# A change to a kernel

A Trainium2 kernel in raw Bass. Each change is traced through the code before it is run; then its result is given, and at the end why.

## The inputs

From the reference program:

~~~python
D_MODEL = 1024
BATCH = 1
SEQ = 512
DEPTH = 2
N_A_LAYERS = DEPTH // 2
N_B_LAYERS = DEPTH - N_A_LAYERS
CONV_WIDTH = 31
FOX_HEADS = 16
FOX_HEAD_DIM = D_MODEL // FOX_HEADS
MEM_LEN = 256
MEM_HEADS = 4
MEM_HEAD_DIM = D_MODEL // MEM_HEADS
D_FF = 4 * D_MODEL
Q_BLOCK = 128
RMS_EPS = 1e-6
LN_EPS = 1e-5
N_MIXERS = 2
N_HEADS = 16
HEAD_DIM = D_MODEL // N_HEADS
CONV_WIDTH_2 = 3
BRANCHES = ((128, 1), (512, 4), (2048, 16))
NUM_BUCKETS = 32
MAX_DISTANCE = 2048
D_FF_2 = ((8 * D_MODEL // 3 + 255) // 256) * 256
EPS = 1e-6
NEG_INF = -1e30
_drawn_inputs = setup_inputs
def setup_inputs(seed=0):
    out = dict(first_inputs(seed))
    for name, value in second_inputs(seed + 1).items():
        if name != "x":
            out[name + "_2"] = value
    return out
def setup_inputs(seed=0):
    import zlib
    import numpy as np
    out = dict(_drawn_inputs(seed))
    spreads = {}
    factors = {'norm_mem_g': 8.0,
     'norm_memsrc_g': 6.78,
     'conv_pw1_b': 4.607,
     'conv_ln_b': 5.295,
     'kv_norm_g': 3.771,
     'rel_bias_2': 3.053}
    for name, (base, spread) in spreads.items():
        noise = np.random.default_rng([zlib.crc32(name.encode()), seed]).standard_normal(out[name].shape)
        drawn = base * np.exp(spread * noise) if base else spread * noise
        out[name] = __import__('jax').numpy.asarray(drawn.astype(out[name].dtype))
    for name, factor in factors.items():
        out[name] = (out[name] * factor).astype(out[name].dtype)
    return out
~~~

## The kernel

This version passes the check below. Parts that the changes do not touch are left out, as marked.

~~~python
from contextlib import ExitStack, contextmanager
import numpy as np
import concourse.bass as bass
from concourse import mybir
P = 128
F32 = mybir.dt.float32
F32R = mybir.dt.float32r
ALU = mybir.AluOpType
ACT = mybir.ActivationFunctionType
AX_X = mybir.AxisListType.X
D = 1024
S = 512
DC = D // P
# ... lines 14 to 18 left out
TAPS = 31
# ... lines 20 to 29 left out
HEADS, HEAD_DIM = 16, 64
MEM_HEADS, MEM_HEAD_DIM = 4, 256
# ... lines 32 to 35 left out
EVEN, ODD = 0, 1
PAIRS = HEADS // 2
SCORED = (0, 2, 3, 1)
# ... lines 39 to 49 left out
GCOLS = 640
# ... lines 51 to 67 left out
PARTIAL_SUMS = (1, 2, 0, 0)
# ... lines 69 to 85 left out
        c.update(part_hi=n, part_lo=n)
    if last:
        c.update(part_hi=n)
# ... lines 89 to 93 left out
VECTORS = {}
def vector_rows():
    rows, at = [], 0
# ... lines 97 to 124 left out
    def at(self, name, more=0):
        v = max(self.count.get(name, 0) + more, 0)
        return v if self.index is None else v + self.index * self.per.get(name, 0)
# ... lines 128 to 136 left out
        before = dict(self.count)
# ... lines 138 to 149 left out
def group_counts(kind, tiles, columns=False, reprep=None, early=None, **_):
# ... lines 151 to 175 left out
def schedule(b, e):
    step, psum_read, t_ready, part_lo = "step", "psum_read", "t_ready", "part_lo"
# ... lines 178 to 181 left out
    def groups(kind, src, rhs, dst=None, first=False, tiles=4, g=0, n=1, c0=None, **kw):
# ... lines 183 to 186 left out
    def normed(kind, src, rhs, dst=None, n=1, **kw):
# ... lines 188 to 192 left out
        groups(kind, src, rhs, dst, n=n - 1, g=1, **kw)
    def add(src, rhs, gain=None, tiles=4, fresh=True, bias=None, row0=0, split=True,
            last=False, twice=None, after=None, since=0):
# ... lines 196 to 234 left out
    def swiglu(layer, next_gain, last=False):
        src, down = f"glu2{layer}", f"down2{layer}"
# ... lines 237 to 245 left out
    def glu(g, gate, value, kind="glu", **kw):
        do("group", group_counts(kind, 4), kind, "pw1", g, "h", None, False, 4, at=g, units=(gate, value), **kw)
    pair_taps = [(p, k) for p in range(4) for k in range(0 if p < DVE_PAIRS else PE_TAPS, TAPS)]
    def taps(n):
        while n and pair_taps:
# ... lines 251 to 254 left out
            done = PARTIAL_SUMS[p] if k + m == TAPS else 0
            do("conv", dict(step=2 * m + done), p, k, m)
    do("prologue", PROLOGUE)
    for half in range(2):
# ... lines 259 to 328 left out
    groups("proj", "fox_wq", "h", "q", first=True, scale=HEAD_DIM ** -0.5)
    groups("proj", "fox_wq", "h", "q", g=1, scale=HEAD_DIM ** -0.5, ahead=WO_AHEAD, early="fox")
    do("attend", attention_counts("fox"), "fox")
    add("fox_wo", "q", gain=gain("norm_mem_g", 1), fresh=False, after="fox")
# ... lines 333 to 341 left out
    normed("proj", "dil_q", "h", "q", scale=HEAD_DIM ** -0.5)
    groups("proj", "dil_q", "h", "q", g=1, scale=HEAD_DIM ** -0.5, columns=True)
    groups("rows", "dil_v", "h", "v", n=2, rows=TB)
    groups("proj", "dil_k", "h", "k")
    groups("proj", "dil_k", "h", "k", g=1, ahead=WO_AHEAD, early="dil")
    do("attend", attention_counts("dil"), "dil")
    add("dil_out", "q", gain=gain("ffn_norm_2", 1), fresh=False, after="dil")
# ... lines 349 to 353 left out
def build_in(nc, A, out, ctx):
    def sem(name):
        return ctx.enter_context(nc.semaphore(name))
    KB = 1024
# ... lines 358 to 362 left out
    def at(name, shape, dt, offset):
        return nc.alloc_sbuf_tensor_at(name, shape, dt, offset=offset)
# ... lines 365 to 367 left out
    R_A0, R_A1, R_T = region(32 * KB), region(32 * KB), region(8 * KB)
    x = at("x", [P, DC, S], F32, R_X)
    h_hi, h_lo = at("h_hi", [P, DC, S], F32R, R_H), at("h_lo", [P, DC, S], F32R, R_H + 16 * KB)
    mid_hi, mid_lo = at("mid_hi", [P, DC, S], F32R, R_MID), at("mid_lo", [P, DC, S], F32R, R_MID + 16 * KB)
    stage = at("stage", [P, SLOTS, 2, COLS], F32, R_ST)
    w_hi = at("w_hi", [P, SLOTS, 2, COLS], F32R, R_W)
# ... lines 374 to 379 stand in the diff
    rstd, acc = at("rstd", [P, S], F32, R_RSTD), at("acc", [P, S], F32, R_ACC)
    sum_hi, sum_lo = at("sum_hi", [P, S], F32R, R_RSTD), at("sum_lo", [P, S], F32R, R_ACC)
    ident, ones_r = at("ident", [P, P], F32, region(512)), at("ones", [P, P], F32R, region(512))
    ones = ones_r[:, :].bitcast(F32)
    mask = at("mask", [P, P], F32, region(512))
    vec = at("vec", [P, n_rows], F32, region((n_rows * 4 + 31) // 32 * 32))
    small = at("small", [P, 64], F32, region(256))
    xnat = at("xnat", [P, TB, D], F32, R_MID)
    vrow = at("vrow", [P, 4, P], F32, R_A0)
    g_tab = at("g_tab", [HEADS, GCOLS], F32, R_A1)
    g_log = at("g_log", [HEADS, GCOLS], F32, R_A1 + 3 * KB)
    onehot_sb = at("onehot_sb", [BUCKETS, GCOLS], F32, R_A1 + 6 * KB)
    relb = at("relb", [BUCKETS, HEADS], F32, R_A1 + 9 * KB)
    memn = at("memn", [P, MB, D], F32, R_A0 + 8 * KB)
    junk = at("junk", [P, D], F32, R_MID + 28 * KB)
    hm_hi = at("hm_hi", [P, DC, MEM], F32R, R_A0 + 16 * KB)
    hm_lo = at("hm_lo", [P, DC, MEM], F32R, R_A0 + 24 * KB)
    km_hi, km_lo = at("km_hi", [P, DC, MEM], F32R, R_A1), at("km_lo", [P, DC, MEM], F32R, R_A1 + 8 * KB)
    vm_hi, vm_lo = at("vm_hi", [P, MB, D], F32R, R_A1 + 16 * KB), at("vm_lo", [P, MB, D], F32R, R_A1 + 24 * KB)
    sq = at("sq", [P, DC, S], F32, R_MID)
    u_pad = at("u_pad", [P, DC, PAD + S], F32, R_MID)
    diag = at("diag", [P, PE_TAPS, 4, SUB], F32, R_MID + 17408)
    half_ident, sub_ident = at("half_ident", [P, 2 * SUB], F32, R_MID + 28 * KB), at("sub_ident", [P, SUB], F32, R_MID + 28 * KB + 256)
    conv = at("conv", [P, DC, S], F32, R_A0)
    z_pad, y2 = at("z_pad", [P, 2, 2 + S], F32, R_A1), at("y2", [P, DC, S], F32, R_A0)
    v = at("v", [P, TB, D], F32, R_MID)
    wf = at("wf", [P, DC, HEADS], F32, R_A0)
    wf_hi, wf_lo = at("wf_hi", [P, DC, P], F32R, R_A0 + 4 * KB), at("wf_lo", [P, DC, P], F32R, R_A0 + 8 * KB)
    f_t = at("f_t", [HEADS, 4, S], F32, R_A0 + 16 * KB)
    WID = 1280
    prob = [at(f"prob{i}", [P, WID], F32, R_H + start * KB) for i, start in enumerate((0, 17, 5, 22))]
    stat = at("stat", [P, 3, 4 * TB], F32, region(12 * TB * 4))
    ident_r, mask_r = at("ident_r", [P, 2, P], F32R, R_ACC), at("mask_r", [P, 2, P], F32R, R_ACC + 1024)
    pt = [[at(f"pt{eo}{i}", [P, WID], F32, start) for i, start in enumerate(starts)]
          for eo, starts in ((EVEN, (R_H + 10 * KB, R_MID + 16 * KB)), (ODD, (R_H + 27 * KB, R_MID + 21 * KB)))]
# ... lines 415 to 421 left out
    operand = {"h": (h_hi, h_lo), "mid": (mid_hi, mid_lo), "q": (q_hi, q_lo), "k": (k_hi, k_lo),
               "hm": (hm_hi, hm_lo), "km": (km_hi, km_lo), "vm": (vm_hi, vm_lo)}
    ps = ctx.enter_context(nc.psum_tensor("ps", [P, 8, S], F32))
    negc_dram = nc.dram_tensor("negc_dram", (HEADS, S), F32, kind="Internal").ap()
    g_dram = nc.dram_tensor("g_dram", (HEADS, GCOLS), F32, kind="Internal").ap()
    skew_dram = nc.dram_tensor("skew_dram", (HEADS, P * GCOLS), F32, kind="Internal").ap()
# ... lines 428 to 438 left out
    part_hi, part_lo = sem("part_hi"), sem("part_lo")
# ... lines 440 to 462 left out
    def half_rows(eo):
        return slice(eo * HEAD_DIM, (eo + 1) * HEAD_DIM)
    def eo_at(eo):
        return 0 if eo == ODD else 1
    def score_at(sb, eo, i):
        return (sb + eo, 0) if i in (3, 1) else (sb + 2 + eo, 0 if i == 2 else 3 * P)
# ... lines 469 to 479 left out
    def proj_parts(dst, lo, at, width):
        to = operand[dst][lo]
        return [(to[:, 4 * at + 2 * a:4 * at + 2 * a + 2, :], t[:, 2 * a:2 * a + 2, 0:width]) for a in range(2)]
    def kv_parts_of(dst, g, lo):
        to = operand[dst][lo]
# ... lines 485 to 492 left out
    for name, first, n in rows:
# ... lines 494 to 496 left out
        done = 0
# ... lines 498 to 511 left out
    def _(sp):
        b = Book(sp)
        def plain(w):
            def src(g, j, row0):
# ... lines 516 to 518 left out
        def pair(wa, wb, off_a=0, off_b=0):
            def src(g, j, row0):
# ... lines 521 to 525 left out
        def by_sub(w):
            def src(g, j, row0):
# ... lines 528 to 544 left out
        def group(kind, src, g, rhs, dst, fresh, tiles, row0=0, first_group=False, after=None, **_):
            nonlocal stage_at
            for j in range(tiles):
# ... lines 548 to 552 left out
                for to, frm in src_of[src](g, j, row0):
                    sp.dma_start(to, frm).then_inc(tile_loaded[slot], 16)
                if first_group and j == 0:
                    r, (frm, n) = row_loads[0]
                    sp.dma_start(r, frm).then_inc(gain_in, 16)
# ... lines 558 to 560 left out
            if first_group:
                for r, (frm, n) in row_loads[1:]:
                    sp.dma_start(r, frm).then_inc(rows_in, 16)
# ... lines 564 to 579 left out
    def _(pool):
# ... lines 581 to 589 left out
        def group(kind, src, g, rhs, dst, fresh, tiles, after=None, **_):
            for j in range(0 if after is None else 2 if after == "mem" else tiles, tiles):
# ... lines 592 to 612 left out
        def attend(kind):
            offs, widths, _keys, _pt = attention_shape(kind)
            if kind == "mem":
                for h in range(MEM_HEADS):
                    for i in range(TB - 1):
                        pool.wait_ge(summed, b.at("summed", TB * h + i + 1))
                        row, n = prob_m[h % 2][:, offs[i]:offs[i] + widths[i]], 4 * (h % 2) + i
# ... lines 620 to 625 left out
            for p in range(PAIRS):
                for eo, i in NORMED:
                    pool.wait_ge(summed, b.at("summed", 4 * p + SUMMED.index((eo, i // 2 * 2)) + 1))
                    k = 2 * (p % 2) + eo
                    row = prob[k][:, offs[i]:offs[i] + widths[i]]
                    over = stat[:, 2, TB * k + i:TB * k + i + 1].broadcast_to([P, widths[i]])
# ... lines 632 to 634 left out
        def kv(src, g, dst, unit, **_):
            group("kv", src, g, "hm", dst, False, KV["tiles"])
        schedule(b, dict(group=group, kv=kv, attend=attend))
    @block.tensor
    def _(pe):
# ... lines 640 to 645 left out
        def sums(bank, of=acc):
            pe.matmul(ps[:, bank, :], ones[:, :], of[:, :], start=True, stop=True).then_inc(pe_side, 1)
        def group(kind, src, g, rhs, dst, fresh, tiles, stats=False, rows=None, width=S, settled=False,
                  columns=False, since=0, two_norms=False, early=None,
                  layer=0, after=None, first_group=False, summed=None, units=None, free=None,
# ... lines 651 to 658 left out
            for j in range(tiles):
# ... lines 660 to 667 left out
                if early and j == 2:
# ... lines 669 to 672 left out
                    if early == "fox":
                        pe.wait_ge(consts, 3)
                    if early == "mem":
                        attention = attention_steps(4 - base)
                        attention[0](0)
                    else:
                        attention = pair_steps(early, 4 - base)
                        for i in SCORED[0:3]:
# ... lines 681 to 685 left out
                    break
                if after:
                    _scores, turn, weigh, a, heads = attention
                    if j == 0:
                        if after == "mem":
# ... lines 691 to 704 stand in the diff
                if (stats or two_norms) and j == tiles - 1:
                    pe.wait_ge(psum_read, b.at("psum_read"))
                    if stats and not first_group:
                        pe.wait_ge(step, b.at("step", 1))
                        pe.matmul(ps[:, 4 - base, :], ones_r[:, :], sum_hi[:, :], start=True, stop=False)
# ... lines 710 to 722 left out
                    pe.wait_ge(part_lo, b.at("part_lo", j + 1 - tiles - since))
                slot, _v = loaded_at(b, j)
                if first_group and j == 0:
                    pe.wait_ge(tile_hi, 1)
                    for ready, mov in ((part_hi, r_hi), (part_lo, r_lo)):
                        pe.wait_ge(ready, 1)
                        for a in range(2):
                            for n in range(4):
                                pe.matmul(ps[:, banks[n], :], w_hi[:, slot, a, n * P:(n + 1) * P], mov[:, a, :],
                                          start=a == 0 and mov is r_hi, stop=False)
# ... lines 733 to 740 left out
                for a in range(2):
                    k = 2 * j + a
                    for n in range(rows or 4):
# ... lines 744 to 750 left out
                        for m, (lhs, mov) in enumerate(passes):
                            last = pe.matmul(ps[:, banks[n], 0:width], lhs, mov, start=k == 0 and m == 0,
# ... lines 753 to 761 left out
        def last_tiles(early, banks, r_hi, r_lo, tiles):
            pe.wait_ge(tile_lo, b.at("tiles", tiles))
            for n in range(4):
                if early in ("fox", "dil") and n == 2:
                    attention[0](0, SCORED[3])
                c = slice(n * P, (n + 1) * P)
                for j in (tiles - 2, tiles - 1):
                    slot, _v = loaded_at(b, j)
                    for a in range(2):
                        k = 2 * j + a
                        for m, (part, mov) in enumerate(((w_hi, r_hi), (w_hi, r_lo), (w_lo, r_hi))):
                            last = pe.matmul(ps[:, banks[n], :], part[:, slot, a, c], mov[:, k, :],
# ... lines 774 to 776 left out
                    elif j == tiles - 1:
# ... lines 778 to 819 left out
        def kv(src, g, dst, unit, free=(), centred=False, **_):
# ... lines 821 to 870 left out
        def gates():
            bank = 4 * b.parity
# ... lines 873 to 875 left out
            for k in range(DC):
                for lhs, mov in ((wf_hi, h_hi), (wf_hi, h_lo), (wf_lo, h_hi)):
                    last = pe.matmul(ps[:, bank, :], lhs[:, k, :], mov[:, k, :], start=n == 0, stop=n == 3 * DC - 1)
                    n += 1
            last.then_inc(pe_side, 1)
        def attention_steps(sb):
            ob, a = 4 - sb, b.here()
            offs, widths, keys, pt = attention_shape("mem")
            heads, dch = MEM_HEADS, MEM_HEAD_DIM // P
            def scores(h):
                for i in range(TB):
                    if h:
                        pe.wait_ge(expd, a.at("expd", TB * (h - 1) + i + 1))
                    n = 0
                    for c in range(h * dch, h * dch + dch):
                        for lhs, mov in ((q_hi, km_hi), (q_hi, km_lo), (q_lo, km_hi)):
                            last = pe.matmul(ps[:, sb + i, 0:widths[i]], lhs[:, c, i * P:(i + 1) * P], mov[:, c, :],
                                             start=n == 0, stop=n == 3 * dch - 1)
                            n += 1
                    last.then_inc(scored, 1)
            def turn(h):
                if h:
                    pe.wait_ge(turned_lo, a.at("turned_lo", h))
                for i in range(TB):
                    if i < TB - 1:
                        pe.wait_ge(normed_p, a.at("normed", (TB - 1) * h + i + 1))
                    else:
                        pe.wait_ge(normed_last, a.at("normed_last", h + 1))
                    for j in keys(i):
                        c = pt[j][0] + i * P - pt[j][1]
                        last = pe.transpose(ps[:, ob + c // S, c % S:c % S + P],
                                            prob_m[h % 2][:, offs[i] + j * P:offs[i] + (j + 1) * P], ident[:, :])
                last.then_inc(turned, 1)
            def weigh(h):
# ... lines 910 to 912 left out
                for dc in range(dch):
                    c, n = h * dch + dc, 0
                    for j, (col, tok) in enumerate(pt):
                        for lhs, mov in ((vm_hi, pt_hi_m), (vm_hi, pt_lo_m), (vm_lo, pt_hi_m)):
                            last = pe.matmul(ps[:, ob + 2 + dc, tok:S], lhs[:, j, c * P:(c + 1) * P],
                                             mov[h % 2][:, col:col + S - tok], start=n == 0, stop=n == 3 * len(pt) - 1)
                            n += 1
                last.then_inc(weighed, 1)
            return scores, turn, weigh, a, heads
        def pair_steps(kind, sb):
            ob, a = 4 - sb, b.here()
            offs, widths, _keys, pt_cols = attention_shape(kind)
            def scores(p, i):
                if p and i == 0:
                    pe.wait_ge(shifted, a.at("shifted", 8 * (p - 1) + SHIFTED.index((EVEN, 2)) + 1))
                if p and i == 3:
# ... lines 929 to 947 stand in the diff
                for of, piece in TURNED:
                    if of != eo:
                        continue
                    if p or eo == EVEN:
                        if piece:
                            pe.wait_ge(copied_rest, a.at("copied_rest", 2 * p + eo_at(eo)))
                        else:
                            pe.wait_ge(copied_first, a.at("copied_first", 2 * p + eo_at(eo)))
                    for j in TURNED_KEYS[piece]:
                        for i in range(j, TB):
                            c = pt_cols[j][0] + i * P - pt_cols[j][1]
                            last = pe.transpose(ps[:, ob + c // S, c % S:c % S + P],
                                                prob[2 * (p % 2) + eo][:, offs[i] + j * P:offs[i] + (j + 1) * P],
                                                ident[:, :])
                    last.then_inc(turned, 1)
            def weigh(p):
# ... lines 964 to 967 left out
                for j, (col, tok) in enumerate(pt_cols):
                    for eo in (EVEN, ODD):
                        d = p * P + eo * HEAD_DIM
                        last = pe.matmul(ps[half_rows(eo), ob + 3, tok:S], v[:, j, d:d + HEAD_DIM],
                                         pt[eo][p % 2][:, col:col + S - tok], start=j == 0, stop=j == TB - 1)
                last.then_inc(weighed, 1)
            return scores, turn, weigh, a, PAIRS
        def attend(kind):
            nonlocal attention
            if kind == "mem":
                scores, turn, weigh, _a, heads = attention
                scores(1)
                pe.wait_ge(psum_read, b.at("psum_read"))
                for h in range(1, heads):
                    turn(h - 1)
                    if h >= 2:
                        weigh(h - 2)
                    if h + 1 < heads:
                        pe.wait_ge(part_lo, b.at("part_lo", h + 1 - (heads - 1)))
                        scores(h + 1)
                return
            scores, turn, weigh, _a, _pairs = attention
            for p in range(1, PAIRS):
                if p == LATE_PAIR:
                    pe.wait_ge(part_lo, b.at("part_lo"))
                for i in SCORED[0:3]:
                    scores(p, i)
# ... lines 995 to 1003 stand in the diff
            sums_bank = halves[0] + TB - 1
            def turn(i, half):
                for a in range(4):
                    last = pe.transpose(ps[:, halves[half] + i, a * P:(a + 1) * P],
                                        x[:, 4 * half + a, i * P:(i + 1) * P], ident[:, :])
                last.then_inc(pe_side, 1)
# ... lines 1010 to 1018 left out
            turn(0, 0)
            turn(1, 0)
            pe.wait_ge(squared, b.at("squared"))
            add_up(t[:, TB - 1, :], False).then_inc(pe_side, 1)
            turn(2, 0)
            pe.wait_ge(psum_read, b.at("psum_read"))
            pe.wait_ge(part_hi, b.at("part_hi"))
            turn(0, 1)
            turn(1, 1)
            pe.wait_ge(act_side, b.at("act_side", 1))
            turn(3, 0)
            turn(2, 1)
            turn(3, 1)
# ... lines 1032 to 1034 left out
    def _(act):
# ... lines 1036 to 1044 left out
        def root(bank, eps, to=rstd):
            act.activation(to[:, :], ps[:, bank, :], ACT.Sqrt, scale=1.0 / D, bias=eps_col(eps)).then_inc(act_side, 1)
# ... lines 1047 to 1050 left out
        def group(kind, src, g, rhs, dst, fresh, tiles, at=0, stats=False, rows=None, width=S, ahead=True,
                  reprep=None, two_norms=False, early=None, split_done=0, after=None, first_group=False,
# ... lines 1053 to 1062 left out
            if early in ("fox", "dil"):
                load_tables, exps, _turned, _out = pair_steps(early, 4 - 4 * b.parity)
                if early == "dil":
# ... lines 1066 to 1071 left out
            elif ahead and reprep is None and not first_group:
                split_tiles(SLOTS + split_done, tiles - 1 - split_done)
            if reprep is not None:
                for m in range(tiles):
# ... lines 1076 to 1078 left out
                    for c in (2 * m, 2 * m + 1):
                        last = act.activation(h_hi[:, c, :], x[:, c, :], ACT.Copy, scale=column(reprep + c))
# ... lines 1081 to 1088 left out
            if two_norms:
# ... lines 1090 to 1092 left out
                act.activation(rstd[:, :], rstd[:, :], ACT.Sqrt, scale=1.0 / D, bias=eps_col(RMS_EPS)).then_inc(act_side, 1)
            if kind == "glu":
                act.wait_ge(psum_read, b.at("psum_read", 1))
                for a in range(2):
                    last = act.activation(t[:, a, :], t[:, a, :], ACT.Sigmoid,
                                          bias=column(VECTORS["conv_pw1_b"] + DC + 2 * at + a))
                last.then_inc(gated, 1)
            if first_group:
                act.wait_ge(step, b.at("step", 1))
                for i in range(MB):
                    act.activation(memn[:, i, :], memn[:, i, :], ACT.Copy, scale=small[:, 2 + i:3 + i]).then_inc(rows_scaled, 1)
# ... lines 1104 to 1113 left out
            if early == "mem":
                exps, norm_last, _turned, _out = attention_steps(4 - 4 * b.parity)
                for i in range(TB):
                    exps(0, i)
                norm_last(0)
            if early in ("fox", "dil"):
                for eo, i in EXPD:
                    exps(0, eo, i)
# ... lines 1122 to 1127 stand in the diff
            elif ahead and not early:
                split_tiles(SLOTS + tiles - 1, 1)
        def kv(src, g, dst, unit, ahead=True, out_first=False, **_):
            if ahead:
                split_tiles(SLOTS, KV["tiles"] - 1)
            if out_first:
                act.wait_ge(keys_out, 64)
            act.wait_ge(tiles_used, b.at("tiles", KV["tiles"]))
            for a, to in enumerate(kv_parts_of(dst, g, 0)):
# ... lines 1137 to 1152 left out
        def rows():
            act.dma_start(memn[:, :, :], A["mem"][0].rearrange("(i p) d -> p i d", p=P)).then_inc(mem_in, 16)
        def mem_rows(before):
# ... lines 1156 to 1159 left out
            act.activation(small[:, 2:4], small[:, 0:2], ACT.Sqrt, scale=1.0 / D, bias=eps_col(RMS_EPS)).then_inc(act_side, 1)
            act.wait_ge(step, b.at("step"))
            act.dma_start(g_dram, g_tab[:, :]).then_inc(g_out, 16)
        def mem_turn(layer, half):
            for m in range(2):
                act.wait_ge(pe_side, b.at("pe_side", m + 1))
                for a in range(2):
                    c = 4 * half + 2 * m + a
                    last = act.activation(hm_hi[:, c, :], ps[:, TURN_UNIT[layer] + m, a * MEM:(a + 1) * MEM],
                                          ACT.Copy, scale=column(VECTORS["norm_memsrc_g"] + DC * layer + c))
                last.then_inc(part_hi, 1)
        def keys_out_dma(since):
            act.wait_ge(part_lo, b.at("part_lo", since))
            for n, part in enumerate(kv_parts):
                act.dma_start(keys_dram[:, 2 * D * n:2 * D * n + 2 * D], part).then_inc(keys_out, 16)
        def keys_back_dma():
            act.wait_ge(weighed, b.at("weighed"))
            act.wait_ge(keys_out, 64)
            for n, part in enumerate(kv_parts):
                act.dma_start(part, keys_dram[:, 2 * D * n:2 * D * n + 2 * D]).then_inc(keys_back, 16)
        def first_hi(gain, p):
            act.wait_ge(pe_side, p + 2)
            for a in range(2):
# ... lines 1183 to 1185 left out
                last = act.activation(h_hi[:, c, :], ps[:, 4 + c % 4, :], ACT.Copy, scale=column(gain + c))
# ... lines 1187 to 1193 left out
        def prep(gain, first, n, split, squares=True, whole=False, last=False, twice=None):
# ... lines 1195 to 1199 left out
            for m in range(n):
                p = first + m
                if not whole:
                    act.wait_ge(psum_read, b.at("psum_read", m + 1 - n))
                if split:
                    for c in (2 * p, 2 * p + 1):
                        last = act.activation(h_hi[:, c, :], x[:, c, :], ACT.Copy, scale=column(gain + c))
# ... lines 1207 to 1258 left out
        def ln_scaled():
            split_tiles(SLOTS, 1)
            for p in range(4):
                act.wait_ge(step, b.at("step", p + 1))
                for c in (2 * p, 2 * p + 1):
                    last = act.activation(conv[:, c, :], conv[:, c, :], ACT.Silu,
                                          scale=column(VECTORS["conv_ln_g"] + c), bias=column(VECTORS["conv_ln_b"] + c))
# ... lines 1266 to 1274 left out
        def gates_sum():
# ... lines 1276 to 1278 left out
            act.activation(f_t[:, 1, :], f_t[:, 1, :], ACT.Exp, scale=-1.0).then_inc(act_side, 1)
# ... lines 1280 to 1289 left out
        def attention_steps(sb):
            ob = 4 - sb
            offs, widths, _keys, _pt = attention_shape("mem")
# ... lines 1293 to 1300 left out
            def norm_last(h):
# ... lines 1302 to 1304 left out
                act.activation(row, row, ACT.Copy, scale=small[:, 24 + n:25 + n]).then_inc(normed_last, 1)
# ... lines 1306 to 1310 left out
            def out_parts(h):
                act.wait_ge(weighed, b.at("weighed", h + 1))
                to, frm = out_of("mem", h, q_hi, ob)
                act.activation(to, frm, ACT.Copy).then_inc(out_hi, 1)
            return exps, norm_last, turned_parts, out_parts
        def pair_steps(kind, sb):
            ob = 4 - sb
            offs, widths, _keys, _pt = attention_shape(kind)
            t_first = t_first_at[free_slots(b)]
            def load_tables(p):
                for eo in (EVEN, ODD):
                    k, h = 2 * (p % 2) + eo, 2 * p + eo
                    to = t_first if p < 2 else t
                    if kind == "fox":
                        src = bass.AP(negc_dram.tensor, h * S, [[0, P], [1, S]])
                    else:
                        src = bass.AP(skew_dram.tensor, h * P * GCOLS + P - 1, [[GCOLS - 1, P], [1, S]])
                    act.dma_start(to[:, k, :], src).then_inc(table_in[k], 16)
# ... lines 1329 to 1345 left out
            def out_parts(p):
# ... lines 1347 to 1349 left out
                to, frm = out_of(kind, p, q_hi, ob)
                act.activation(to, frm, ACT.Copy).then_inc(out_hi, 1)
# ... lines 1352 to 1391 left out
        def output():
# ... lines 1393 to 1397 left out
            for i in range(TB):
                act.wait_ge(pe_side, b.at("pe_side", LAST_TURNS.index((i, 1)) + 1))
                act.activation(xnat[:, i, S:2 * S], ps[:, halves[1] + i, :], ACT.Copy, scale=small[:, 4 + i:5 + i]).then_inc(gated, 1)
# ... lines 1401 to 1406 left out
    def _(dve):
        b = Book(dve)
        rstd2 = rstd[:, :].unsqueeze(1).broadcast_to([P, 2, S])
        def lo_of(to, value, hi):
            return dve.tensor_tensor(to, value, hi.bitcast(F32), ALU.subtract)
# ... lines 1412 to 1422 left out
        def group(kind, src, g, rhs, dst, fresh, tiles, at=0, stats=False, rows=None, width=S, scale=None,
# ... lines 1424 to 1449 left out
            if stats and not first_group:
                dve.wait_ge(act_side, b.at("act_side", 1))
                lo_of(sum_lo[:, :], acc[:, :], sum_hi[:, :]).then_inc(step, 1)
# ... lines 1453 to 1468 left out
            if early:
                return last_proj(banks, scale, dst)
# ... lines 1471 to 1473 left out
            for a in range(2):
                bank, here = ps[:, banks[2 * a]:banks[2 * a] + 2, :], t[:, 2 * a:2 * a + 2, :]
                if kind == "glu" and a == 1:
                    here = bank
                if kind == "add":
# ... lines 1479 to 1484 left out
                    else:
                        last = dve.tensor_tensor(x[:, cs[0]:cs[1] + 1, :], bank, x[:, cs[0]:cs[1] + 1, :], ALU.add)
                elif rows:
# ... lines 1488 to 1490 left out
                elif scale:
                    last = dve.scalar_tensor_tensor(out=here, in0=bank, scalar=scale, in1=rstd2, op0=ALU.mult,
                                                    op1=ALU.mult)
                else:
                    last = dve.tensor_tensor(here, bank, rstd2, ALU.mult)
# ... lines 1496 to 1506 left out
            if kind == "gate":
# ... lines 1508 to 1512 left out
                lo_of(mid_lo[:, cs, :], t[:, 2:4, :], mid_hi[:, cs, :]).then_inc(part_lo, 1)
            if kind in ("relu2", "bmul"):
# ... lines 1515 to 1522 left out
                    last.then_inc(t_ready, 1)
                for a in range(2):
                    here, cs = t[:, 2 * a:2 * a + 2, :], slice(4 * at + 2 * a, 4 * at + 2 * a + 2)
                    dve.wait_ge(part_hi, b.at("part_hi", a + 1))
                    lo_of(mid_lo[:, cs, :], here, mid_hi[:, cs, :]).then_inc(part_lo, 1)
# ... lines 1528 to 1533 stand in the diff
                if at == 0:
                    dve.memset(z_pad[:, :, 0:2], 0.0)
                dve.tensor_tensor(z_pad[:, :, 2:2 + S], t[:, 0:2, :], t[:, 2:4, :], ALU.mult).then_inc(step, 1)
                for k in range(3):
                    dve.wait_ge(step, b.at("step", k + 1))
                    for a in range(2):
                        c = 2 * at + a
                        w = column(VECTORS["conv_kernel_2"] + DC * k + c)
# ... lines 1542 to 1560 left out
        def last_proj(banks, scale, dst):
            for first, n in ((0, 2), (2, 1), (3, 1)):
# ... lines 1563 to 1566 left out
                here, bank = t[:, first:first + n, :], ps[:, banks[first]:banks[first] + n, :]
                over = rstd[:, :].unsqueeze(1).broadcast_to([P, n, S])
                if scale:
                    last = dve.scalar_tensor_tensor(out=here, in0=bank, scalar=scale, in1=over, op0=ALU.mult, op1=ALU.mult)
                else:
                    last = dve.tensor_tensor(here, bank, over, ALU.mult)
# ... lines 1573 to 1583 stand in the diff
            dve.wait_ge(pe_side, 1)
            dve.tensor_copy(vec[:, 0:FIRST_ROWS], ps[:, 2, 0:FIRST_ROWS]).then_inc(step, 1)
        def first_lo(gain, p):
            dve.wait_ge(pe_side, p + 2)
            dve.tensor_copy(x[:, 2 * p + 1, :], ps[:, 5 + 2 * (p % 2), :]).then_inc(taken, 1)
            dve.wait_ge(part_hi, p + 1)
# ... lines 1590 to 1604 left out
        def mem_turn(layer, half):
            for m in range(2):
                dve.wait_ge(part_hi, b.at("part_hi", m + 1))
                for a in range(2):
                    c = 4 * half + 2 * m + a
                    last = dve.scalar_tensor_tensor(
                        out=hm_lo[:, c, :], in0=ps[:, TURN_UNIT[layer] + m, a * MEM:(a + 1) * MEM],
                        scalar=column(VECTORS["norm_memsrc_g"] + DC * layer + c), in1=hm_hi[:, c, :].bitcast(F32),
                        op0=ALU.mult, op1=ALU.subtract)
                last.then_inc(part_lo, 1)
        def kv(src, g, dst, unit, **_):
            for a, (to, hi) in enumerate(zip(kv_parts_of(dst, g, 1), kv_parts_of(dst, g, 0))):
                dve.wait_ge(part_hi, b.at("part_hi", a + 1))
                lo_of(to, ps[:, unit + a, :], hi).then_inc(part_lo, 1)
        def take(p, a, done, to=acc):
            if p == 0:
                dve.tensor_tensor(to[:, :], t[:, a, :], t[:, a + 1, :], ALU.add).then_inc(step, 1)
                return done + 1
            dve.tensor_tensor(t[:, a, :], t[:, a, :], t[:, a + 1, :], ALU.add).then_inc(step, 1)
            dve.wait_ge(step, b.at("step", done + 1))
            dve.tensor_tensor(to[:, :], to[:, :], t[:, a, :], ALU.add).then_inc(step, 1)
            return done + 2
        def prep(gain, first, n, split, squares=True, whole=False, last=False, twice=None):
            done = 0
            if twice is not None:
                for m in range(n):
                    p = first + m
                    dve.wait_ge(squared, b.at("squared", 2 * m + 1))
                    done = take(p, 0, done)
# ... lines 1634 to 1636 left out
                    done = take(p, 2, done, rstd)
                return
            for m in range(n):
                p = first + m
                if not whole:
# ... lines 1642 to 1645 left out
                if squares:
                    dve.wait_ge(squared, b.at("squared", m + 1))
                    done = take(p, 2 * (p % 2), done)
        def prep_all(gain, squares=True):
            dve.wait_ge(psum_read, b.at("psum_read"))
            dve.wait_ge(step, b.at("step"))
            prep(gain, 0, 4, True, squares, whole=True)
        def conv_taps(pair, first, n):
# ... lines 1654 to 1656 left out
            if first == start:
# ... lines 1658 to 1660 left out
                for a, c in enumerate(cs):
# ... lines 1662 to 1705 left out
        def ln_scaled():
# ... lines 1707 to 1714 left out
            for p in range(4):
                cs = slice(2 * p, 2 * p + 2)
                dve.wait_ge(part_hi, b.at("part_hi", p + 1))
                lo_of(mid_lo[:, cs, :], conv[:, cs, :], mid_hi[:, cs, :]).then_inc(part_lo, 1)
        def gates_split():
# ... lines 1720 to 1729 left out
            lo_of(wf_lo[:, :, 0:HEADS], wf[:, :, :], wf_hi[:, :, 0:HEADS]).then_inc(step, 1)
        def gates():
            dve.wait_ge(pe_side, b.at("pe_side", 1))
            for a in range(2):
                half = slice(a * S // 2, (a + 1) * S // 2)
# ... lines 1735 to 1746 left out
        def scale_x():
            dve.wait_ge(psum_read, b.at("psum_read"))
            for p in range(4):
                pair = x[:, 2 * p:2 * p + 2, :]
                dve.tensor_tensor(pair, pair, acc[:, :].unsqueeze(1).broadcast_to([P, 2, S]), ALU.mult).then_inc(step, 1)
        def attention_steps(sb):
            ob = 4 - sb
            _offs, widths, _keys, _pt = attention_shape("mem")
            def peak(h, i):
                n = 4 * (h % 2) + i
                dve.wait_ge(scored, b.at("scored", TB * h + i + 1))
                dve.reduce_max(small[:, 8 + n:9 + n], ps[:, sb + i, 0:widths[i]], AX_X, negate=True).then_inc(maxed, 1)
# ... lines 1759 to 1762 left out
            def turned_parts(h):
                dve.wait_ge(turned_hi, b.at("turned_hi", h + 1))
                lo_of(pt_lo_m[h % 2][:, :], flat(ps[:, ob:ob + 3, :], MB * S), pt_hi_m[h % 2][:, :]).then_inc(turned_lo, 1)
            def out_parts(h):
                dve.wait_ge(out_hi, b.at("out_hi", h + 1))
                to, frm = out_of("mem", h, q_lo, ob)
                lo_of(to, frm, out_of("mem", h, q_hi, ob)[0]).then_inc(out_lo, 1)
            return peak, over_sum, turned_parts, out_parts
        def pair_steps(kind, sb):
            ob = 4 - sb
            offs, widths, _keys, _pt = attention_shape(kind)
            t_first = t_first_at[free_slots(b)]
            def shift(p, eo, i):
                if not 0 <= p < PAIRS:
                    return
                k, w = 2 * (p % 2) + eo, widths[i]
# ... lines 1779 to 1782 left out
                dve.wait_ge(scored, b.at("scored", 8 * p + 2 * SCORED.index(last) + eo + 1))
                (bank, col), row = score_at(sb, eo, i), prob[k][:, offs[i]:offs[i] + w]
                tables, n = t_first if p < 2 else t, TB * k + i
                table = tables[:, k, S - w:S] if kind == "dil" else tables[:, k, 0:w]
                dve.tensor_tensor_reduce(row, ps[:, bank, col:col + w], table, scale=-1.0, scalar=3.0e38, op0=ALU.add,
# ... lines 1788 to 1803 left out
            def out_parts(p):
# ... lines 1805 to 1807 left out
                to, frm = out_of(kind, p, q_lo, ob)
                lo_of(to, frm, out_of(kind, p, q_hi, ob)[0]).then_inc(out_lo, 1)
            return shift, over_sum, copy_first, out_parts
        def attend(kind):
            if kind == "mem":
                peak, over_sum, turned_parts, out_parts = attention_steps(4 * b.parity)
                for h in range(MEM_HEADS + 2):
                    now = 0 < h < MEM_HEADS
                    if now:
                        peak(h, 0)
                        peak(h, 1)
                        over_sum(h, 0)
                        peak(h, 2)
# ... lines 1821 to 1827 stand in the diff
                        over_sum(h, 2)
                        over_sum(h, 3)
                    if h >= 2:
                        out_parts(h - 2)
                return
            shift, over_sum, copy_first, out_parts = pair_steps(kind, 4 * b.parity)
            for p in range(1, PAIRS + 2):
                shift(p, EVEN, 0)
                shift(p, ODD, 3)
                shift(p, EVEN, 3)
                shift(p, ODD, 2)
                shift(p, ODD, 0)
                shift(p, EVEN, 2)
                over_sum(p, ODD, 2)
                copy_first(p - 1, ODD)
                shift(p, ODD, 1)
                shift(p, EVEN, 1)
                if p == 1:
                    proj_lo("q" if kind == "fox" else "k", 1, b.at("part_hi"))
                over_sum(p, ODD, 0)
                out_parts(p - 2)
                copy_first(p - 1, EVEN)
                over_sum(p, EVEN, 0)
                over_sum(p, EVEN, 2)
# ... lines 1852 to 1862 left out
INPUTS = ["x", "mem", "norm_mix_g", "norm_mem_g", "norm_memsrc_g", "norm_ff_g", "mem_wq", "mem_wk", "mem_wv",
# ... lines 1864 to 1881 left out
~~~

## The check

Each version is built for the chip and then run in the instruction-level simulator with its race detector on. The run must end, and the outputs must be finite and agree with the reference within bounds. A version can fail by a data race, a semaphore race, a deadlock, NaN or inf, wrong values, a read of memory that it has not written, or a refusal by the build. The simulator fills memory that was never written with NaN and refuses most reads of bytes that still belong to an earlier tile.

## Change 1, to the kernel above

~~~diff
--- before.py
+++ after.py
@@ -374,6 +374,7 @@
     w_lo = at("w_lo", [P, SLOTS, 2, COLS], F32R, R_W + 16 * KB)
     q_hi, q_lo = at("q_hi", [P, DC, S], F32R, R_A0), at("q_lo", [P, DC, S], F32R, R_A0 + 16 * KB)
     k_hi, k_lo = at("k_hi", [P, DC, S], F32R, R_A1), at("k_lo", [P, DC, S], F32R, R_A1 + 16 * KB)
+    q_plain, k_plain = at("q_plain", [P, DC, S], F32, R_A0), at("k_plain", [P, DC, S], F32, R_A1)
     t = at("t", [P, 4, S], F32, R_T)
     R_ACC = region(2 * KB)
     R_RSTD = region(2 * KB)
@@ -691,14 +692,14 @@
                             pe.wait_ge(expd, a.at("expd", TB * heads))
                         else:
                             pe.wait_ge(shifted, a.at("shifted", 2 * TB * heads))
+                    if j == 1:
+                        if after != "mem":
                             turn(heads - 1, ODD)
                             weigh(heads - 2)
-                    if j == 1:
-                        if after == "mem":
+                            turn(heads - 1, EVEN)
+                        else:
                             turn(heads - 1)
                             weigh(heads - 2)
-                        else:
-                            turn(heads - 1, EVEN)
                     if j == 2:
                         weigh(heads - 1)
                     pe.wait_ge(out_lo, a.at("out_lo", (j + 1) * heads // tiles))
@@ -929,19 +930,40 @@
                     pe.wait_ge(shifted, a.at("shifted", 8 * (p - 1) + SHIFTED.index((EVEN, 1)) + 1))
                 if i == 1:
                     pe.wait_ge(shifted, a.at("shifted", 8 * p + SHIFTED.index((EVEN, 3)) + 1))
-                for m, (lhs, mov) in enumerate(((q_hi, k_hi), (q_hi, k_lo), (q_lo, k_hi))):
+                def products(i, start, stop):
                     last = []
                     for eo in (EVEN, ODD):
                         (bank, col), r = score_at(sb, eo, i), half_rows(eo)
-                        last.append(pe.matmul(ps[:, bank, col:col + widths[i]], lhs[r, p, i * P:(i + 1) * P],
-                                              mov[r, p, 0:widths[i]], start=m == 0, stop=m == 2))
-                    if kind == "fox" and m == 0:
                         for half in range(2):
-                            for eo in (EVEN, ODD):
-                                (bank, col), r = score_at(sb, eo, i), half_rows(eo)
-                                pe.matmul(ps[:, bank, col + i * P:col + (i + 1) * P], ident_r[r, half, :],
-                                          mask_r[r, half, :], start=False, stop=False)
-                for matmul in last:
+                            q = i * P + half * HEAD_DIM
+                            matmul = pe.matmul(ps[half_rows(half), bank, col:col + widths[i]], q_plain[r, p, q:q + HEAD_DIM],
+                                               k_plain[r, p, 0:widths[i]], start=start, stop=stop)
+                        last.append(matmul)
+                    return last
+                def masks(i):
+                    for half in range(2):
+                        last = []
+                        for eo in (EVEN, ODD):
+                            (bank, col), r = score_at(sb, eo, i), half_rows(eo)
+                            if i == 2:
+                                last.append(pe.matmul(ps[:, bank, 2 * P:4 * P], ident_r[r, half, :],
+                                                      mask_r[r, half, :].unsqueeze(1).broadcast_to([HEAD_DIM, 2, P]),
+                                                      start=False, stop=half == 1))
+                            else:
+                                last.append(pe.matmul(ps[:, bank, col + i * P:col + (i + 1) * P], ident_r[r, half, :],
+                                                      mask_r[r, half, :], start=False, stop=half == 1))
+                    return last
+                if kind == "dil":
+                    done = products(i, True, True)
+                elif i == 0:
+                    products(2, True, False)
+                    done = products(0, False, False) + masks(2)
+                elif i == 2:
+                    done = []
+                else:
+                    products(i, True, False)
+                    done = masks(i)
+                for matmul in done:
                     matmul.then_inc(scored, 1)
             def turn(p, eo):
                 pe.wait_ge(normed_p, a.at("normed", 8 * p + (4 if eo == ODD else 8)))
@@ -995,9 +1017,9 @@
                 if p == 1:
                     pe.wait_ge(psum_read, b.at("psum_read"))
                 turn(p - 1, ODD)
-                scores(p, SCORED[3])
                 if p >= 2:
                     weigh(p - 2)
+                scores(p, SCORED[3])
                 turn(p - 1, EVEN)
         def output():
             halves = (4 * b.parity, 4 - 4 * b.parity)
@@ -1122,6 +1144,9 @@
             if kind == "proj":
                 for a, (to, frm) in enumerate(proj_parts(dst, 0, at, width)):
                     act.wait_ge(psum_read, b.at("psum_read", a + 1))
+                    if not src.startswith("mem"):
+                        whole = q_plain if dst == "q" else k_plain
+                        to = whole[:, 4 * at + 2 * a:4 * at + 2 * a + 2, :]
                     act.activation(to, frm, ACT.Copy).then_inc(part_hi, 1)
             if early == "mem":
                 split_tiles(SLOTS + WO_AHEAD, tiles - WO_AHEAD)
@@ -1528,6 +1553,8 @@
             if kind == "proj":
                 for a, ((to, frm), (hi, _f)) in enumerate(zip(proj_parts(dst, 1, at, width), proj_parts(dst, 0, at, width))):
                     dve.wait_ge(part_hi, b.at("part_hi", before + a + 1))
+                    if not src.startswith("mem"):
+                        hi = (q_plain if dst == "q" else k_plain)[:, 4 * at + 2 * a:4 * at + 2 * a + 2, :]
                     lo_of(to, frm, hi).then_inc(part_lo, 1)
             if kind == "cu":
                 dve.wait_ge(psum_read, b.at("psum_read", 2))
@@ -1573,11 +1600,14 @@
                 if first != 2:
                     last.then_inc(psum_read, 1)
                 else:
-                    proj_lo(dst, 0, b.at("part_hi", 1))
-        def proj_lo(dst, a, hi_done):
+                    proj_lo(dst, 0, b.at("part_hi", 1), plain=not scale or scale == HEAD_DIM ** -0.5)
+        def proj_lo(dst, a, hi_done, plain=True):
             to, frm = proj_parts(dst, 1, 1, S)[a]
             dve.wait_ge(part_hi, hi_done)
-            lo_of(to, frm, proj_parts(dst, 0, 1, S)[a][0]).then_inc(part_lo, 1)
+            hi = proj_parts(dst, 0, 1, S)[a][0]
+            if plain:
+                hi = (q_plain if dst == "q" else k_plain)[:, 4 + 2 * a:6 + 2 * a, :]
+            lo_of(to, frm, hi).then_inc(part_lo, 1)
         def prologue():
             dve.memset(small[:, 40:41], RMS_EPS)
             dve.memset(small[:, 41:42], LN_EPS)
@@ -1821,7 +1851,7 @@
                         over_sum(h, 1)
                         peak(h, 3)
                     if h == 1:
-                        proj_lo("q", 1, b.at("part_hi"))
+                        proj_lo("q", 1, b.at("part_hi"), plain=False)
                     if 1 <= h <= MEM_HEADS:
                         turned_parts(h - 1)
                     if now:
~~~

### Trace

1. The diff, hunk by hunk.
- Hunk 1: adds `q_plain` (F32, R_A0) and `k_plain` (F32, R_A1), shape [128, 8, 512], on the bytes of `q_hi` and `k_hi` (F32R).
- Hunk 2 (PE `group`, `after`): `turn(heads - 1, ODD)` and `weigh(heads - 2)` move from j == 0 to j == 1. Touches banks `ob`..`ob + 3`, `turned`, `weighed`, `out_lo`.
- Hunk 3 (PE `scores`): three F32R passes become one F32 pass, split into two 64-column matmuls per `eo`. For fox, blocks 2 and 0 are issued together. Touches banks `sb`..`sb + 3`, `scored`, `shifted`, `mask_r`.
- Hunk 4 (PE `attend`): `weigh(p - 2)` now comes before `scores(p, 1)`.
- Hunk 5 (ACT `proj`): non-mem sources write through `q_plain`/`k_plain`.
- Hunks 6 to 8 (DVE): `lo_of` reads `hi` under the plain name; `proj_lo` gains `plain`.

2. Who writes the plain names? ACT writes `whole[:, 4 * at + 2 * a:...]` for fox_wq, dil_q and dil_k: at = 0 gives chunks 0-3, at = 1 gives chunks 4-7. Chunk p is what `scores(p, i)` reads. The write keeps `.then_inc(part_hi, 1)`. The PE waits on `part_lo` at `LATE_PAIR`, and DVE raises `part_lo` only after waiting on `part_hi`. The early-group waits for pair 0 (lines 669-672) are left out. The fox K projection lies in lines 259-328, also left out. If it is a `proj` with dst "k", hunk 5 covers it. The mem path passes `plain=False`, and its scale is not `HEAD_DIM ** -0.5` unless it is absent; the schedule line is not printed.

3. Counts of `scored` per pair, where DVE waits for `8 * p + 2 * SCORED.index(last) + eo + 1`.
- dil: each `scores` returns 2 matmuls, so 8 per pair in the old order.
- fox: i = 0 gives `products(0)` (2) plus `masks(2)` (2), i = 2 gives 0, and i = 3 and i = 1 give 2 each. The total is 8.
- For p = 0, values 1 and 2 mark block 0 EVEN and ODD, and values 3 and 4 mark block 2. These match `SCORED.index` 0 and 1.

The counts agree. What the values now guarantee is a separate matter.

4. Banks and bits, fox, i = 0, with `sb` taken as 0. `score_at` puts block 2 at bank 2 + eo, column 0, width 384, and block 0 at bank 2 + eo, column 384, width 128. `products(2, True, False)` clears the bits of the bank on quadrants 0-1 (half 0), then quadrants 2-3 (half 1). The Trainium skill, "PSUM — Partial Sum Buffer", states that the clear covers the whole bank on the quadrants written, so half 1 leaves half 0 alone. `products(0, False, False)` finds its bits clear at columns 384-511 and overwrites. `masks(2)` writes `2 * P:4 * P`, columns 256-511: the diagonal of block 2 (256-383) and all of block 0 (384-511). The broadcast [64, 2, 128] supplies 256 columns, within one bank. The bits there are set, so the mask adds. The arithmetic is right once `masks(2)` has finished.

5. Does the reader of block 0 wait for that mask? Value 1 (EVEN) is attached to the last matmul of `products(0)`, and four mask matmuls follow it into banks 2 and 3, columns 256-511. In the old code the mask came before the increment. The DVE order is EVEN 0, ODD 3, EVEN 3, ODD 2, ODD 0, EVEN 2, so `shift(p, EVEN, 0)` is the first read. It waits on `SCORED.index(last)`, and `last` is defined in lines 1779-1782, which are left out.

6. What the printed lines say about `last`. In the passing code `scores(p, 0)` and `scores(p, 2)` run back to back, with no wait for i == 2, into the same bank 2. A DVE read of bank 2 after value `8p + 1` would overlap PE writes of block 2 to that bank on all quadrants. The PSUM page calls this a collision even at disjoint columns. The name `last`, used in place of `i`, fits a map from block 0 to block 2, the last writer of the bank. With last = 2, `shift(p, EVEN, 0)` waits for `8p + 3`: 3 at p = 0, 27 at p = 3, 59 at p = 7. That value is raised by the half-1 EVEN mask matmul, the last write to bank 2. ODD waits for `8p + 4`, the last write to bank 3. The skill's "TensorE: Matmul & The Clock Gate" states that matmuls start and end in program order, so earlier writes are done. The suspicion closes on that reading; the defining line itself is unseen.

7. Write after read on banks 2 and 3. `if p and i == 0` waits for `shifted` up to (EVEN, 2) of pair p - 1. That is the sixth shift, after EVEN 0, ODD 2 and ODD 0. All reads of both banks precede it, so the earlier issue of block 2 is covered. Blocks 3 and 1 keep their waits on (EVEN, 1) and (EVEN, 3).

8. dil, with `products(0, True, True)` then `products(2, True, True)` in one bank. The second start clears bits only. Block 0's data at columns 384-511 stays, and nothing accumulates onto it afterwards.

9. Legality and tiles. The stationary operand is [64, 64] F32 and the moving operand is [64, ≤512] F32, both starting at partition 0 or 64. The output starts at partition 0 or 64 in one bank. `weigh` already writes `ps[half_rows(eo), ...]` from F32 operands. The new pairing is row tile 64 with column tile 0 or 64, which is a legal position. EVEN (rows 0-63) and ODD (rows 64-127) write different banks, and the masks use the same rows `r` for a given bank. No bank receives two row tiles.

10. Mixed names on R_A0. `out_parts` later writes `q_hi` as F32R over bytes PE read as `q_plain`. ACT waits on `weighed` (lines left out), and `weigh(p)` follows `scores(p)` on PE. The `fox_wo` matmul reads `q_hi` after `out_lo`, so it reads F32R-written data. `q_lo` after a plain projection is value minus itself, zero and finite, and `scores` no longer reads it. `k_hi` is no longer read as F32R in the printed lines.

11. Reordering. In hunk 2, j = 0 waits for `out_lo` ≥ 1 · 8 / 4 = 2, which needs `weigh(0)` and `weigh(1)`, both issued in `attend`. At j = 1 the wait is 4 and at j = 2 it is 6, which needs `weigh(5)`, issued at p = 7. `weigh(6)` comes at j = 1 and `weigh(7)` at j = 2, before the wait for 8 at j = 3. The weight tiles of j = 0 do not depend on `turn(7)`; ACT's split order there is unprinted. In hunk 4, `weigh(p - 2)` needs copies of pair p - 2. DVE issues `copy_first(p - 2, EVEN)` in trip p - 1, before any shift of pair p. The ACT copies follow `turn(p - 2, ODD)` and `turn(p - 2, EVEN)`, already issued. No cycle appears. `turn` and `weigh` keep their relative order.

12. Weighing. No printed line shows a certain fault. The riskiest new access is `masks(2)` writing columns 384-511 after the increment on `products(0)`. It is closed by the `scored` wait through `SCORED.index(last)`, provided `last` maps 0 to 2 as the shared bank requires. Lesser risks are the unseen writer of the fox keys and accumulation checks on the `start=False` block. The forecast is a pass.

Verdict before the run: it passes the check (chance of passing: 62 in 100).

### Result

The version passed the check.

## Why change 1 passed

A near version read memory that it had not written, or went out of bounds:

~~~text
RuntimeError: Attempt to read data for sbuf tensor k_hi_59 (id: 16) accessed memory that's potentially conflicting with
  - k_plain_62 (line 364, 
~~~

From that version to this one:

~~~diff
--- before.py
+++ after.py
@@ -1554,4 +1554,6 @@
                 for a, ((to, frm), (hi, _f)) in enumerate(zip(proj_parts(dst, 1, at, width), proj_parts(dst, 0, at, width))):
                     dve.wait_ge(part_hi, b.at("part_hi", before + a + 1))
+                    if not src.startswith("mem"):
+                        hi = (q_plain if dst == "q" else k_plain)[:, 4 * at + 2 * a:4 * at + 2 * a + 2, :]
                     lo_of(to, frm, hi).then_inc(part_lo, 1)
             if kind == "cu":
@@ -1599,9 +1601,12 @@
                     last.then_inc(psum_read, 1)
                 else:
-                    proj_lo(dst, 0, b.at("part_hi", 1))
-        def proj_lo(dst, a, hi_done):
+                    proj_lo(dst, 0, b.at("part_hi", 1), plain=not scale or scale == HEAD_DIM ** -0.5)
+        def proj_lo(dst, a, hi_done, plain=True):
             to, frm = proj_parts(dst, 1, 1, S)[a]
             dve.wait_ge(part_hi, hi_done)
-            lo_of(to, frm, proj_parts(dst, 0, 1, S)[a][0]).then_inc(part_lo, 1)
+            hi = proj_parts(dst, 0, 1, S)[a][0]
+            if plain:
+                hi = (q_plain if dst == "q" else k_plain)[:, 4 + 2 * a:6 + 2 * a, :]
+            lo_of(to, frm, hi).then_inc(part_lo, 1)
         def prologue():
             dve.memset(small[:, 40:41], RMS_EPS)
@@ -1847,5 +1852,5 @@
                         peak(h, 3)
                     if h == 1:
-                        proj_lo("q", 1, b.at("part_hi"))
+                        proj_lo("q", 1, b.at("part_hi"), plain=False)
                     if 1 <= h <= MEM_HEADS:
                         turned_parts(h - 1)
~~~

The place most easily broken is the naming of shared bytes. ACT now writes non-mem projections through `q_plain`/`k_plain`, which lie on the bytes of `q_hi`/`k_hi`. The rule comes from the check and the message: the simulator refuses most reads under one tensor's name of bytes that belong to another.

In the earlier kernel ACT wrote and `lo_of` read under the same name, which protected that read. The near version kept DVE reading `hi` from `proj_parts(dst, 0, ...)`, and `hi.bitcast(F32)` still names `k_hi`. Its message names `k_hi_59` against `k_plain_62`. The reader is likely `lo_of(to, frm, hi)` in the `proj` loop on the first key projection; the message does not name it.

The line `hi = (q_plain if dst == "q" else k_plain)[:, 4 * at + 2 * a:4 * at + 2 * a + 2, :]` makes the reader match the writer. `proj_lo` does the same for chunks 4-5 and 6-7. `plain=False` keeps chunks 6-7 of the mem query on `q_hi`, where ACT still writes them; the opposite choice was not run.

Both names address the same bytes, so the refusal is likely the checker's alone. The simulator pass settles nothing about the chip.

The trace in hindsight. The forecast was right. Steps 2 and 10 carried it: "Who writes the plain names?" and "`k_hi` is no longer read". Step 1 noted that `lo_of` reads `hi` under the plain name, but no step said that the pass depends on it, and step 12 ranked `masks(2)` as the riskiest access.

Step 5 is false in "attached to the last matmul of `products(0)`": value 1 rides on the second of four matmuls, and six follow it, two ODD products and four masks.

Step 6 guessed the left-out `last`. Step 2 rested on the unprinted mem scale and fox key writer, step 10 on ACT's `weighed` wait, step 11 on ACT's split order. The pass settles these doubts for the simulator.

To carry over. When a change adds a second SBUF tensor on the bytes of an existing one and moves a write to it, list every later reader of those bytes, helpers such as `lo_of` and `proj_lo` included. Check that each reads under the name last written on its path, since a `bitcast` keeps the old name.
